# A change to a kernel

A Trainium2 kernel in raw Bass. Each change is traced through the code before it is run; then its result is given, and at the end why.

## The inputs

From the reference program:

~~~python
D_MODEL = 1024
BATCH = 1
SEQ = 256
DEPTH = 2
GRID_W = 64
CTX_LEN = 256
EPS = 1e-6
D_FF = 2816
LRU_WIDTH = 512
LRU_HEADS = 8
LRU_HEAD_DIM = LRU_WIDTH // LRU_HEADS
CONV_WIDTH = 4
CONV_LEFT = 2
RG_C = 8.0
MLP_GROUPS = 4
MLP_GROUP_DIM = 128
MLP_WIDTH = MLP_GROUPS * MLP_GROUP_DIM
CHUNK = 128
ROWS_PER_CHUNK = CHUNK // GRID_W
MIX_WIDTH = LRU_WIDTH + MLP_WIDTH
IN_PROJ_WIDTH = 2 * LRU_WIDTH + 2 * MLP_WIDTH
N_MOD = 9
kernel_name = "hybrid_rglru_chunkmlp_macaron_dit"
_drawn_inputs = setup_inputs
def setup_inputs(seed: int = 0) -> dict:
    key = jax.random.key(seed)
    ks = jax.random.split(key, 32)
    f32 = jnp.float32
    def nrm(k, shape, s):
        return jax.random.normal(k, shape, f32) * s
    def gain(k, shape):
        return 1.0 + 0.02 * jax.random.normal(k, shape, f32)
    u = jax.random.uniform(ks[20], (DEPTH, 2, LRU_WIDTH), f32, minval=0.9, maxval=0.999)
    a0 = u ** (1.0 / RG_C)
    lru_lambda = jnp.log(a0) - jnp.log1p(-a0)
    return {
        "x": nrm(ks[0], (BATCH, SEQ, D_MODEL), 1.0),
        "c": nrm(ks[1], (BATCH, D_MODEL), 1.0),
        "ctx": nrm(ks[2], (BATCH, CTX_LEN, D_MODEL), 1.0),
        "c_ctx": nrm(ks[3], (D_MODEL,), 1.0),
        "w_ada": nrm(ks[4], (DEPTH, D_MODEL, N_MOD * D_MODEL), 0.5 * D_MODEL ** -0.5),
        "b_ada": nrm(ks[5], (DEPTH, N_MOD * D_MODEL), 0.02),
        "ffn1_norm_g": gain(ks[6], (DEPTH, D_MODEL)),
        "ffn1_w_in": nrm(ks[7], (DEPTH, D_MODEL, 2 * D_FF), D_MODEL ** -0.5),
        "ffn1_w_out": nrm(ks[8], (DEPTH, D_FF, D_MODEL), D_FF ** -0.5),
        "mix_norm_g": gain(ks[9], (DEPTH, D_MODEL)),
        "w_in_mix": nrm(ks[10], (DEPTH, D_MODEL, IN_PROJ_WIDTH), D_MODEL ** -0.5),
        "lru_conv_w": nrm(ks[11], (DEPTH, CONV_WIDTH, LRU_WIDTH), CONV_WIDTH ** -0.5),
        "lru_conv_b": nrm(ks[12], (DEPTH, LRU_WIDTH), 0.02),
        "lru_w_r": nrm(ks[13], (DEPTH, 2, LRU_HEADS, LRU_HEAD_DIM, LRU_HEAD_DIM), LRU_HEAD_DIM ** -0.5),
        "lru_b_r": nrm(ks[14], (DEPTH, 2, LRU_WIDTH), 0.02),
        "lru_w_i": nrm(ks[15], (DEPTH, 2, LRU_HEADS, LRU_HEAD_DIM, LRU_HEAD_DIM), LRU_HEAD_DIM ** -0.5),
        "lru_b_i": nrm(ks[16], (DEPTH, 2, LRU_WIDTH), 0.02),
        "lru_lambda": lru_lambda,
        "sgu_norm_g": gain(ks[17], (DEPTH, MLP_WIDTH)),
        "sgu_w": nrm(ks[18], (DEPTH, MLP_GROUPS, CHUNK, CHUNK), CHUNK ** -0.5),
        "sgu_b": nrm(ks[19], (DEPTH, MLP_GROUPS, CHUNK), 0.02),
        "w_out_mix": nrm(ks[21], (DEPTH, MIX_WIDTH, D_MODEL), MIX_WIDTH ** -0.5),
        "ffn2_norm_g": gain(ks[22], (DEPTH, D_MODEL)),
        "ffn2_w_in": nrm(ks[23], (DEPTH, D_MODEL, 2 * D_FF), D_MODEL ** -0.5),
        "ffn2_w_out": nrm(ks[24], (DEPTH, D_FF, D_MODEL), D_FF ** -0.5),
        "final_norm_g": gain(ks[25], (D_MODEL,)),
    }
def setup_inputs(seed=0):
    import zlib
    import numpy as np
    out = dict(_drawn_inputs(seed))
    spreads = {}
    factors = {'ffn1_norm_g': 8.0,
     'mix_norm_g': 3.915,
     'lru_b_r': 37.353,
     'lru_b_i': 32.555,
     'sgu_norm_g': 8.0,
     'sgu_b': 8.0,
     'ffn2_norm_g': 8.0,
     'final_norm_g': 7.949,
     'lru_conv_b': 3.174}
    for name, (base, spread) in spreads.items():
        noise = np.random.default_rng([zlib.crc32(name.encode()), seed]).standard_normal(out[name].shape)
        drawn = base * np.exp(spread * noise) if base else spread * noise
        out[name] = __import__('jax').numpy.asarray(drawn.astype(out[name].dtype))
    for name, factor in factors.items():
        out[name] = (out[name] * factor).astype(out[name].dtype)
    return out
~~~

## The kernel

This version passes the check below. Parts that the changes do not touch are left out, as marked.

~~~python
from contextlib import ExitStack
import numpy as np
import concourse.bass as bass
from concourse import mybir
F32 = mybir.dt.float32
F32R = mybir.dt.float32r
ACT = mybir.ActivationFunctionType
ALU = mybir.AluOpType
AX_X = mybir.AxisListType.X
P = 128
D = 1024
KD = D // P
SEQ = 256
T = 512
DFF = 2816
KF = DFF // P
DEPTH = 2
LT = 4
NMOD = 9
EPS = 1e-6
RING = 4
SLOT = 8 * P
UP_SLOTS = 2 * KF
DOWN_SLOTS = 24
IN_SLOTS = 16
OUT_SLOTS = 8
LAYER_SLOTS = 2 * (UP_SLOTS + DOWN_SLOTS) + IN_SLOTS + OUT_SLOTS
SLOTS = DEPTH * LAYER_SLOTS
ADA_ORDER = [(0, 2), (0, 3), (0, 4), (0, 5), (0, 6), (0, 7), (0, 8), (1, 0), (1, 1), (1, 2),
             (1, 3), (1, 4), (1, 5), (1, 6), (1, 7), (1, 8)]
assert sorted(ADA_ORDER) == [(l, m) for l in range(DEPTH) for m in range(NMOD)][2:]
UP_MODS = {(0, 0): 4, (0, 1): 4, (1, 0): 4, (1, 1): 0}
DOWN_MODS = {(0, 0): 2, (0, 1): 1, (1, 0): 1, (1, 1): 0}
RING_FROM = 4
GATE_LAG = 3
GATE_HIGH_AT = (1, 2, 5, 7)
GATE_LOW_AT = (0, 1, 5, 7)
SIDE = 3
SWEEP_LAG = 2
X_PIECES = 4
WARM_UP = 8
HEAD_AHEAD = 3
ADA_RING = 2
LAT0 = 112
Y_ORDER = [(0, 1, 2, 3, 4, 5, 6, 7), (0, 1, 2, 4, 5, 6, 7, 3)]
C_CVEC = 0
C_BADA = C_CVEC + KD * 2
C_GAIN = C_BADA + DEPTH * NMOD * KD
C_CONV = C_GAIN + (DEPTH * 3 + 1) * KD
C_BR = C_CONV + DEPTH * 5 * LT
C_BI = C_BR + DEPTH * 2 * LT
C_LAM = C_BI + DEPTH * 2 * LT
C_SGU = C_LAM + DEPTH * 2 * LT
N_PAR = C_SGU + DEPTH * LT
# ... lines 55 to 77 left out
AT = schedule()
def build(nc, x_t, params, head_w, ada_w, weights, gate_w, sgu_w, sgu_b, out):
    with ExitStack() as ctx:
        def sb(name, shape, dt=F32, scope=ctx):
            return scope.enter_context(nc.sbuf_tensor(name, shape, dt))
        def sem(name):
            return ctx.enter_context(nc.semaphore(name))
        res = sb("res", [P, KD, T])
        with ExitStack() as down_scope:
            down_acc = [sb(f"down_acc{i}", [P, 2, D], F32, down_scope) for i in range(2)]
        z_hi = sb("z_hi", [P, KD, T], F32R)
        z_lo = sb("z_lo", [P, KD, T], F32R)
        raw = sb("raw", [P, RING, SLOT])
        w_hi = sb("w_hi", [P, RING, SLOT], F32R)
        w_lo = sb("w_lo", [P, RING, SLOT], F32R)
        ada_raw = sb("ada_raw", [P, ADA_RING, D])
        bd = ada_raw.rearrange("p r (b c) -> p (r b) c", c=P)
        sel = sb("sel", [P, 2, 32])
        ada_turned = sb("ada_turned", [P, 2 * KD, 32])
        scr = sb("scr", [P, 3, T])
# ... lines 98 to 100 left out
        gates = sb("gates", [P, DEPTH * 3, KD, 2])
        par = sb("par", [P, N_PAR])
        c_cols = sb("c_cols", [P, KD, 32])
        ident = sb("ident", [P, P])
        ones = sb("ones", [P, P])
        lam_t = sb("lam_t", [P, 6, DEPTH * 2 * LT])
        half_b = sb("half_b", [P, 2, DEPTH * 2 * LT])
        tok = sb("tok", [P, 4])
        tokr = sb("tokr", [P, 4])
        mhalf = sb("mhalf", [P, 4])
        bn6 = sb("bn6", [P, 4, 6])
        bn2 = sb("bn2", [P, 4, 2])
        warm = sb("warm", [P, 1])
        base_gain = sb("base_gain", [P, KD])
        with ExitStack() as head_scope:
            ada_head = sb("ada_head", [P, KD, KD * 2 * P], F32, head_scope)
            head_sq = sb("head_sq", [P, KD, T], F32, head_scope)
        with ExitStack() as up_scope:
            sb("up_h_hi", [P, KF - 4, T], F32, up_scope)
# ... lines 120 to 132 left out
        def over(name):
            with ExitStack() as scope:
                return sb(name, [P, SLOT], F32R, scope)
# ... lines 136 to 155 left out
        v_n = sb("v_n", [P, 4, 512])
        with ExitStack() as gate_scope:
            bd_high = sb("bd_high", [P, 16, P], F32R, gate_scope)
        y_sgu = sb("y_sgu", [P, LT, T])
        xpad = sb("xpad", [P, 2, 2, SEQ + 3])
        xc = sb("xc", [P, LT, T])
        bd_low = sb("bd_low", [P, 16, P], F32R)
        ws = sb("ws", [P, LT, P])
        bs = sb("bs", [P, LT, P])
        bank = [ctx.enter_context(nc.psum_tensor(f"bank{i}", [P, 512], F32)) for i in range(8)]
        pa, po, p_ada, p_misc = bank[0:4], bank[4:6], bank[6], bank[7]
        x_bank = pa[0:3] + po[1:2]
        def ss_bank(n, s):
            return ((po[0], pa[3]) if n == 0 else (p_misc, po[0]))[s]
        def spread_bank(n, s):
            return ((po[1], pa[3]) if n == 0 else (po[1], p_misc))[s]
        raw_in = [sem(f"raw_in{i}") for i in range(RING)]
        ada_in = [sem(f"ada_in{i}") for i in range(ADA_RING)]
        hi_ready, lo_ready, slot_done = sem("hi_ready"), sem("lo_ready"), sem("slot_done")
# ... lines 175 to 179 left out
        par_in, out_done, mix_in, bd_in = sem("par_in"), sem("out_done"), sem("mix_in"), sem("bd_in")
        const_ready, cvec_ready = sem("const_ready"), sem("cvec_ready")
        prepped, pool_chain, dve_chain, act_chain = sem("prepped"), sem("pool_chain"), sem("dve_chain"), sem("act_chain")
        silu_ready, hid_ready = sem("silu_ready"), sem("hid_ready")
        hid_hi_ready, hid_lo_ready = sem("hid_hi_ready"), sem("hid_lo_ready")
        res_ready, sq_ready, sqsum_ready = sem("res_ready"), sem("sq_ready"), sem("sqsum_ready")
        lat_done, res_lat_ready, sq_lat_ready = sem("lat_done"), sem("res_lat_ready"), sem("sq_lat_ready")
        total_ready = sem("total_ready")
        ss_done, var_ready, rstd_ready = sem("ss_done"), sem("var_ready"), sem("rstd_ready")
        bcast_done = sem("bcast_done")
        gain_ready, base_gain_ready = sem("gain_ready"), sem("base_gain_ready")
        zt_ready, z_hi_ready, z_ready = sem("zt_ready"), sem("z_hi_ready"), sem("z_ready")
        copy_ready, xc_ready, gate_mm = sem("copy_ready"), sem("xc_ready"), sem("gate_mm")
        split_hi_ready, split_lo_ready = sem("split_hi_ready"), sem("split_lo_ready")
        ti_ready, exp_ready = sem("ti_ready"), sem("exp_ready")
        sqrt_ready, scan_ready = sem("sqrt_ready"), sem("scan_ready")
        gelu_ready, vvar_ready, vrstd_ready = sem("gelu_ready"), sem("vvar_ready"), sem("vrstd_ready")
        vn_ready, spatial_mm, zz_ready = sem("vn_ready"), sem("spatial_mm"), sem("zz_ready")
        y_ready, y_hi_ready, y_lo_ready = sem("y_ready"), sem("y_hi_ready"), sem("y_lo_ready")
        lam_ready, bd_zero, pad_zero = sem("lam_ready"), sem("bd_zero"), sem("pad_zero")
        block = ctx.enter_context(nc.Block())
        COLS = (slice(0, SEQ), slice(SEQ, T))
        LATENT, CONTEXT, BOTH = (COLS[0], COLS[0]), (COLS[1], COLS[1]), (slice(0, T), slice(0, T))
        ALONE = (COLS[0], slice(LAT0, LAT0 + SEQ))
        def all_of(n_streams):
            return BOTH if n_streams == 2 else ALONE
        def y_of(l):
            return (y_hi_alone, y_lo_alone, COLS[0]) if l == DEPTH - 1 else (y_hi, y_lo, slice(0, T))
        def y_count(l, k):
            return KD * l + Y_ORDER[l].index(k) + 1
        def row_cols(n, s):
            return COLS[s] if streams(dft(n)) == 2 else ALONE[1]
        HID0 = 2
        MODS0 = 1
        HID_LO0 = 1
        def dft(n):
            return SEQ if n >= 5 else T
        def gate_banks(l, u):
            return pa[2:4] if l == DEPTH - 1 and u % 2 else [p_ada, p_misc]
        def streams(width):
            return 1 if width == SEQ else 2
        def halves(n):
            return sum(streams(dft(i)) for i in range(n))
        def ring_piece(at, t):
            m, k = divmod(t - at["first"], KD)
            return (at["mod"] + m, k) if 0 <= m < at["mods"] else None
        def ring_full(at, t):
            m, k = divmod(t - at["first"], KD)
            if k or not 1 <= m <= at["mods"] or (m % 2 and m < at["mods"]):
                return ()
            return range(at["mod"] + (m - 1) // 2 * 2, at["mod"] + m)
        def acc_count(mod, k, st):
            return mod * 2 * (KD - 1) + (k - 1) * 2 + st + 1
        def acc_of(at, mod):
            return (down_acc if at["first"] == 0 else up_acc)[(mod - at["mod"]) % 2]
        def pieces(n):
            both = range(streams(dft(n)))
            return [(k, s) for k in range(KD) for s in both] if n == 0 else [(k, s) for s in both for k in range(KD)]
        def z_piece(n, k, s):
            return KD * halves(n) + pieces(n).index((k, s)) + 1
        def split_rows(n):
            return () if n == 0 or streams(dft(n)) == 1 else (6, 7) if n % 3 == 2 else (7,)
        def split_before(n):
            return sum(len(split_rows(i)) for i in range(n))
        def pool_sums(n):
            return sum(6 if len(split_rows(i)) < 2 else 5 for i in range(1, n + 1))
        def tail_bank(d, s, n):
            if n % 3 == 2 and d < 2:
                return (p_ada, p_misc)[d]
            if n == 3 * DEPTH - 1 and d in (4, 5):
                return pa[d - 4]
            return po[d % 2] if s == 0 or d not in split_rows(n) else pa[3] if d == KD - 1 else p_ada
        @block.sync
        def _(sp):
            def slot_dma(s, r):
                if isinstance(s, int) and s >= SLOTS:
                    return
                if not isinstance(s, int) or s >= RING:
                    sp.wait_ge(lo_ready, s - (RING - 1))
                src = weights[s] if isinstance(s, int) else weights[bass.ds(s, 1)].rearrange("a p n -> p (a n)")
                sp.dma_start(raw[:, r, :], src).then_inc(raw_in[r], 16)
            def piece_dma(at, t):
# ... lines 262 to 266 left out
                if u >= ADA_RING:
# ... lines 268 to 270 left out
                    else:
                        sp.wait_ge(acc_done, acc_count(m, kk, 1))
                sp.dma_start(ada_raw[:, u % ADA_RING, :], ada_w[u]).then_inc(ada_in[u % ADA_RING], 16)
            def stage(base):
                def body(i):
                    for q in range(4):
                        slot_dma(base + 8 + i * 4 + q, q)
                return body
            def run(body, n, peel):
                if n - peel > 0:
                    with sp.Fori(0, n - peel) as i:
                        body(i)
                for i in range(n - peel, n):
                    body(i)
            for i in range(X_PIECES):
                rows = slice(i * KD // X_PIECES, (i + 1) * KD // X_PIECES)
                sp.dma_start(res[:, rows, :], x_t[:, rows, :]).then_inc(x_in[i], 16)
                if i == 1:
                    sp.dma_start(par[:], params).then_inc(par_in, 16)
            slot_dma(0, 0)
            for k in range(KD):
                sp.dma_start(ada_head[:, k, :], head_w[k]).then_inc(head_in[k], 16)
                if k in (0, 1, 5):
                    q = {0: 1, 1: 2, 5: 3}[k]
# ... lines 295 to 297 left out
            for l in range(DEPTH):
                for f in range(2):
# ... lines 300 to 308 left out
                    for t in range(DOWN_SLOTS):
                        piece_dma(down, t + ADA_RING)
                        slot_dma(down["slot"] + 8 + t, t % RING)
                        if f == 0 and t == KD * down["mods"]:
                            sp.wait_ge(acc_done, acc_count(down["mod"] + down["mods"] - 1, KD - 1, 1))
                            for a in range(2):
                                sp.dma_start(bd[64 * a:64 * a + 64, :, 64 * a:64 * a + 64], gate_w[l, a]).then_inc(bd_in, 16)
                    if f == 0:
                        sp.wait_ge(slot_done, down["slot"] + DOWN_SLOTS)
                        sp.dma_start(ws[:], sgu_w[l]).then_inc(mix_in, 16)
                        sp.dma_start(bs[:], sgu_b[l].partition_broadcast(P)).then_inc(mix_in, 16)
                        body = stage(AT[l, "in"]["slot"])
                        run(body, IN_SLOTS // 4, 0)
                        sp.wait_ge(slot_done, AT[l, "out"]["slot"])
                        if l == 0:
                            sp.wait_ge(split_lo_ready, LT)
                        for i in range(2):
                            body(IN_SLOTS // 4 + i)
            for k in range(0, KD, 2):
                sp.wait_ge(zt_ready, KD * halves(3 * DEPTH) + k + 2)
                sp.dma_start(out[:, k:k + 2, :], res[:, k:k + 2, 0:SEQ]).then_inc(out_done, 16)
            sp.wait_ge(out_done, 16 * KD // 2)
        @block.tensor
        def _(pe):
            def product(bank, blk, r, x_hi, x_lo, k, part, start, stop, ahead=None):
                c = slice(blk * P, (blk + 1) * P)
                to, at = part
                high, low = (w_hi[:, r, c], w_lo[:, r, c]) if ahead is None else (ahead_hi[ahead][:, c], ahead_lo[ahead][:, c])
                for i, (w, x) in enumerate(((high, x_hi), (high, x_lo), (low, x_hi))):
                    m = pe.matmul(bank[:, to], w, x[:, k, at], start=start and i == 0,
                                  stop=stop and i == 2, skip_group_check=True)
                return m
            def ring_sum(at, t):
# ... lines 342 to 346 left out
                for i, mod in enumerate(full):
                    w = acc_of(at, mod).rearrange("p s (b j i) -> p s b j i", b=KD, j=4)
                    for st in range(2):
                        for j in range(4):
                            m = pe.matmul(p_ada[32 * j:32 * j + 32, i * 256:i * 256 + 256], sel[:, st, :], w[:, st, :, j, :],
                                          start=(st == 0), stop=(st == 1), tile_position=(0, 32 * j))
                m.then_inc(acc_read, len(full))
            def sums(dst, src, s, start, stop):
                for j in range(2):
                    m = 2 * s + j
                    mm = pe.matmul(dst[:, j:j + 1], scr[:, src, m * P:(m + 1) * P], ones[:, 0:1],
                                   start=start and j == 0, stop=stop, skip_group_check=True)
                return mm
            def spread(dst, s):
                for j in range(2):
                    m = 2 * s + j
                    mm = pe.matmul(dst[:, m * P:(m + 1) * P], tokr[:, m:m + 1].to_broadcast([P, P]), ident[:],
                                   start=True, stop=True)
                return mm
            def throwaway(n, bank, width=P):
                for i in range(n):
                    pe.matmul(bank[:, 0:width].rearrange("p (m j) -> p m j", j=P), ident[:],
                              ident[:].unsqueeze(1).to_broadcast([P, width // P, P]), start=True, stop=True)
            def norm_sums(n, s):
                if n == 0:
                    pe.wait_ge(const_ready, 1)
                    pe.wait_ge(head_sum, KD - 1)
                    sums(ss_bank(n, s), 2, s, True, True).then_inc(ss_done, 1)
                    return
                if split_rows(n):
                    pe.wait_ge(res_ready, HID0 + KD * n - len(split_rows(n)))
                    pe.wait_ge(total_ready, 2 * (n - 1) + s + 1)
                    sums(ss_bank(n, s), 2, s, True, True).then_inc(ss_done, 1)
                    return
                pe.wait_ge(sqsum_ready, pool_sums(n))
                pe.wait_ge(res_ready, HID0 + KD * n - 1)
                sums(ss_bank(n, s), 2, s, True, False)
                pe.wait_ge(sq_ready, KD * (n + 1))
                sums(ss_bank(n, s), 1, s, False, True).then_inc(ss_done, 1)
            def norm_spread(n, s):
                pe.wait_ge(rstd_ready, halves(n) + s + 1)
                spread(spread_bank(n, s), s).then_inc(bcast_done, 1)
            def norm(n):
                norm_sums(n, 0)
                if n < 3 * DEPTH:
                    throwaway(4, pa[SIDE])
                norm_spread(n, 0)
                if n < 3 * DEPTH:
                    throwaway(6, pa[SIDE])
            def head_unit(b):
                if b >= 2:
                    pe.wait_ge(head_turned, b - 1)
                pe.wait_ge(head_in[b], 16)
                w = ada_head[:, b, :].rearrange("p (k m j i) -> p k m j i", k=KD, m=2, j=4)
                for k in range(KD):
                    for j in range(4):
                        m = pe.matmul((p_ada, p_misc)[b % 2][32 * j:32 * j + 32, 0:64], c_cols[:, k, :], w[:, k, :, j, :],
                                      start=(k == 0), stop=(k == KD - 1), tile_position=(0, 32 * j))
                m.then_inc(head_mm, 1)
            def first_slots(n, base, banks):
                if n == 0:
                    def swept(k, q):
                        if not 0 <= k < KD:
                            return
                        if k == 0:
                            pe.wait_ge(lo_ready, base + q + 1)
                        pe.wait_ge(z_ready, z_piece(n, k, 1))
                        m = product(banks[q], k, q, z_hi, z_lo, k, BOTH, k == 0, k == KD - 1)
                        if k == KD - 1:
                            m.then_inc(slot_done, 1)
# ... lines 417 to 465 left out
                def slot(i, p):
                    q = p % 4
                    j2 = at["ffn"] * KF + i * 2 + p // 2
                    pe.wait_ge(lo_ready, at["slot"] + i * 4 + p + 1)
                    if q % 2 == 0:
                        pe.wait_ge(hid_ready, HID0 - 1 + j2)
                    for k in range(KD):
                        m = product(pa[q], k, q, z_hi, z_lo, k, part, k == 0, k == KD - 1)
                    m.then_inc(slot_done, 1)
# ... lines 475 to 599 left out
                def block(d, k):
                    ahead = d - 4 if l == DEPTH - 1 and 4 <= d < 7 else None
                    return product(tail_bank(d, 0, n), k, d % RING, high, low, k, (cols, cols), k == order[0], k == order[-1], ahead)
                def begin(d):
                    pe.wait_ge(lo_ready, at["slot"] + 1 + d)
                    if d in (2, 3):
                        pe.wait_ge(zz_ready, 4 * l + d + 1)
                    elif l == DEPTH - 1 and d in (4, 5):
                        pe.wait_ge(y_ready, y_count(l, d))
                    elif l == DEPTH - 1:
                        pe.wait_ge(res_ready, HID0 - 3 + at["tile"] + d)
                    else:
                        pe.wait_ge(res_ready, HID0 - 1 + at["tile"] + d)
                def slot(d):
                    begin(d)
                    for k in order:
                        m = block(d, k)
                    m.then_inc(slot_done, 1)
# ... lines 618 to 680 left out
        def _(act):
            def split_hi(s, r):
                if isinstance(s, int) and s >= SLOTS:
                    return
                if isinstance(s, int):
                    act.wait_ge(raw_in[r], 16 * (s // RING + 1))
                act.activation(w_hi[:, r, :], raw[:, r, :], ACT.Copy).then_inc(hi_ready, 1)
            def square_free(d, n):
                if n and d >= 3 and d <= 1 + pool_sums(n) - pool_sums(n - 1):
                    act.wait_ge(sqsum_ready, pool_sums(n - 1) + d - 2)
            def square(d, n):
                w = dft(n)
                square_free(d, n)
                if n:
                    act.wait_ge(res_ready, HID0 + KD * (n - 1) + d + 1)
                dst = head_sq[:, d, :] if n == 0 else scr[:, 2 if d == 0 else d % 2, 0:w]
                act.activation(dst, res[:, d, 0:w], ACT.Square).then_inc(sq_ready, 1)
            def square_half(d, n, s):
                if s == 0:
                    act.wait_ge(sqsum_ready, pool_sums(n - 1) + d - 2)
                    act.wait_ge(res_lat_ready, split_before(n) + split_rows(n).index(d) + 1)
                else:
                    act.wait_ge(res_ready, HID0 + KD * (n - 1) + d + 1)
                act.activation(scr[:, d % 2, COLS[s]], res[:, d, COLS[s]], ACT.Square).then_inc(
                    sq_ready if s else sq_lat_ready, 1)
            def by_gain(d):
                g = C_GAIN + 3 * DEPTH * KD + d
                act.activation(res[:, d, 0:SEQ], res[:, d, 0:SEQ], ACT.Copy, scale=par[:, g:g + 1]).then_inc(gain_ready, 1)
            def norm(n, base):
                if n == 3 * DEPTH:
                    return
                def z_high(k, s):
                    act.wait_ge(zt_ready, z_piece(n, k, s))
                    act.activation(z_hi[:, k, row_cols(n, s)], scr[:, k % 3, COLS[s]], ACT.Identity,
                                   bias=n_shift[:, n, k, s:s + 1]).then_inc(z_hi_ready, 1)
                if not split_rows(n):
                    for k, s in pieces(n):
                        z_high(k, s)
                        if n == 0 and s == 1:
                            for q in {0: (2,), 6: (3,)}.get(k, ()):
                                split_hi(q, q)
                        if n == 0 and s == 1 and k == 4:
                            act.wait_ge(lam_ready, 1)
                            act.activation(lam_t[:, 1, :], lam_t[:, 0, :], ACT.Exp, scale=-1.0).then_inc(lam_ready, 1)
                    if n == 0:
                        act.activation(warm[:], ones[:, 0:1], ACT.Silu)
                    return
                def weight(q):
                    act.wait_ge(slot_done, base - 3 + q)
                    split_hi(base + q, q)
                for d in split_rows(n):
                    square_half(d, n, 0)
                if split_rows(n)[0] == 7:
                    weight(1)
                    z_high(0, 0)
                    z_high(1, 0)
                    weight(2)
                    z_high(2, 0)
                    z_high(3, 0)
                    square_half(7, n, 1)
                else:
                    weight(2)
                    square_half(6, n, 1)
                    for k in range(4):
                        z_high(k, 0)
                    square_half(7, n, 1)
                for k in range(4, KD):
                    z_high(k, 0)
                weight(3)
                for k in range(KD):
                    z_high(k, 1)
            def ring_acts(at, t):
                row = ring_piece(at, t)
                if row is not None and row[1] == 0:
                    mod = row[0]
                    act.wait_ge(ada_in[0], 16 * (mod * KD // ADA_RING + 1))
                    if mod >= 2:
                        act.wait_ge(acc_read, mod - 1)
                    for st in range(2):
                        act.activation(acc_of(at, mod)[:, st, :], ada_raw[:, 0, :], ACT.Copy,
                                       scale=c_cols[:, 0, st:st + 1]).then_inc(acc_first, 1)
            def up_stage(l, f):
                at = AT[l, "up", f]
                w = dft(3 * l + 2 * f)
                for t in range(UP_SLOTS):
# ... lines 766 to 769 left out
                    if q % 2 == 0:
                        act.activation(scr[:, q // 2, 0:w], pa[q][:, 0:w], ACT.Silu).then_inc(silu_ready, 1)
                    else:
                        act.wait_ge(hid_ready, HID0 + 1 + j)
                        act.activation(h_hi[:, jj, all_of(streams(w))[1]], scr[:, 2, 0:w], ACT.Copy).then_inc(hid_hi_ready, 1)
                    ring_acts(at, t)
            def down_stage(l, f):
                at = AT[l, "down", f]
                n = 3 * l + 2 * f + 1
                for q in range(DOWN_SLOTS - (3 if split_rows(n) else 0)):
                    act.wait_ge(slot_done, at["slot"] + q + 1)
                    if q == DOWN_SLOTS - 1:
                        square(KD - 1, n)
                    split_hi(at["slot"] + q + 4, q % 4)
                    if q % 3 == 2 and q < DOWN_SLOTS - 1:
                        square(q // 3, n)
                    if q % 3 == 2 and n == 3 * DEPTH:
                        act.wait_ge(sq_ready, KD * n + q // 3 + 1)
                        by_gain(q // 3)
                    ring_acts(at, q)
                norm(n, at["slot"] + DOWN_SLOTS)
            def gate_hi(t):
                if t >= 2:
                    act.wait_ge(gate_mm, 2 * (t - 1))
                act.wait_ge(xc_ready, t + 1)
                act.activation(xc_high[:, t % 2, :], xc[:, t, :], ACT.Copy).then_inc(split_hi_ready, 1)
            def weight_ahead(slot, i):
                act.wait_ge(raw_in[i], 16 * (slot // RING + 1))
                if i > 0:
                    act.wait_ge(scan_ready, 4 * (DEPTH - 1) + 3)
                act.activation(ahead_hi[i][:], raw[:, i, :], ACT.Copy).then_inc(hi_ready, 1)
            def in_stage(l):
                at = AT[l, "in"]
                wl = SEQ if l == DEPTH - 1 else T
                ns = wl // SEQ
                if l == 0:
                    act.wait_ge(bd_in, 32)
                    act.wait_ge(bd_zero, 1)
                    for t in range(LT):
                        act.activation(bd_high[:, t::LT, :], bd[:, t::LT, :], ACT.Copy).then_inc(split_hi_ready, 1)
                for q in range(IN_SLOTS):
                    act.wait_ge(slot_done, at["slot"] + q + 1)
                    kind, t = q // 4, q % 4
                    if kind == 0:
# ... lines 814 to 818 left out
                        act.activation(xpad[:, t % 2, :, 2:2 + SEQ], x_bank[t].rearrange("p (s n) -> p s n", s=2),
                                       ACT.Copy).then_inc(copy_ready, 1)
                    if kind == 2:
                        act.activation(gl[:, t, 0:wl], po[t % 2][:, 0:wl], ACT.Copy).then_inc(copy_ready, 1)
                    if l == 0 and q == GATE_HIGH_AT[0]:
                        gate_hi(0)
# ... lines 825 to 922 left out
        def _(dve):
            chain = [0]
            def link(ins):
                chain[0] += 1
                ins.then_inc(dve_chain, 1)
                dve.wait_ge(dve_chain, chain[0])
            def split_lo(s, r):
                if isinstance(s, int) and s >= SLOTS:
                    return
                dve.wait_ge(hi_ready, s + 1)
                dve.tensor_tensor(w_lo[:, r, :], raw[:, r, :], w_hi[:, r, :].bitcast(F32), ALU.subtract).then_inc(lo_ready, 1)
            def ada_turn(mod, n):
                dve.wait_ge(mods_ready, MODS0 + mod)
                dve.transpose(ada_turned[:, 0:n * KD, :].rearrange("p b r -> p (b r)"), p_ada[:, 0:n * 256]).then_inc(turned, n)
                dve.wait_ge(turned, mod + n)
                dve.tensor_copy(mods[:, mod * KD:(mod + n) * KD, :], ada_turned[:, 0:n * KD, 0:2]).then_inc(mods_ready, n)
            def residual(n, d, s, ready):
                if d == 0 and s == 0:
                    dve.wait_ge(prepped, 2 * n - 1)
                m = dve.scalar_tensor_tensor(res[:, d, COLS[s]], tail_bank(d, s, n)[:, COLS[s]], gates[:, n - 1, d, s:s + 1],
                                             res[:, d, COLS[s]], ALU.mult, ALU.add)
                if ready is not None:
                    m.then_inc(ready, 1)
            def add_square(n, d):
                w = dft(n)
                dve.wait_ge(sq_ready, KD * n + d + 1)
                if d > 1:
                    dve.wait_ge(sqsum_ready, pool_sums(n - 1) + d - 1)
                dve.tensor_tensor(scr[:, 2, 0:w], scr[:, 2, 0:w], scr[:, d % 2, 0:w], ALU.add).then_inc(sqsum_ready, 1)
            def residual_row(n, d):
                both = streams(dft(n)) == 2
                residual(n, d, 0, None if both else res_ready)
                if both:
                    residual(n, d, 1, res_ready)
            def norm(n, base):
                w = dft(n)
                if n == 0:
                    for d in range(1, KD):
# ... lines 961 to 963 left out
                        dve.tensor_tensor(scr[:, 2, :], head_sq[:, 0, :] if d == 1 else scr[:, 2, :], head_sq[:, d, :],
                                          ALU.add).then_inc(head_sum, 1)
                def variance(s):
                    dve.wait_ge(ss_done, halves(n) + s + 1)
                    dve.tensor_scalar(tok[:, 2 * s:2 * s + 2], ss_bank(n, s)[:, 0:2], 1.0 / D, EPS,
                                      ALU.mult, ALU.add).then_inc(var_ready, 1)
                def total(s):
                    rows = split_rows(n)
                    dve.wait_ge(sqsum_ready, pool_sums(n))
                    for i, d in enumerate(rows):
                        dve.wait_ge(sq_ready if s else sq_lat_ready, KD * n + d + 1 if s else split_before(n) + i + 1)
                        m = dve.tensor_tensor(scr[:, 2, COLS[s]], scr[:, 2, COLS[s]], scr[:, d % 2, COLS[s]], ALU.add)
                        if d == rows[-1]:
                            m.then_inc(total_ready, 1)
                        else:
                            link(m)
                for i, d in enumerate(split_rows(n)):
                    dve.wait_ge(lat_done, split_before(n) + i + 1)
                    residual(n, d, 0, res_lat_ready)
                if split_rows(n):
                    total(0)
                if n == 0:
                    split_lo(0, 0)
                variance(0)
                if n == 0:
                    variance(1)
                if split_rows(n) == (6, 7):
                    dve.wait_ge(slot_done, base - 1)
                    residual(n, 6, 1, res_ready)
                    split_lo(base + 2, 2)
                elif split_rows(n):
                    split_lo(base + 1, 1)
                if 0 < n < 3 * DEPTH:
                    dve.wait_ge(prepped, 2 * n)
                if n == 3 * DEPTH:
                    dve.wait_ge(bcast_done, halves(n) + 1)
                    for k in range(0, KD, 2):
                        dve.wait_ge(gain_ready, k + 2)
                        dve.tensor_tensor(res[:, k:k + 2, 0:w], res[:, k:k + 2, 0:w],
                                          po[1][:, 0:w].unsqueeze(1).to_broadcast([P, 2, w]), ALU.mult).then_inc(zt_ready, 2)
                    return
                def scaled(k, s):
                    if k >= 3:
                        dve.wait_ge(z_ready, z_piece(n, k - 3, s))
                    bank = spread_bank(n, s)
                    dve.wait_ge(bcast_done, halves(n) + s + 1)
                    dve.scalar_tensor_tensor(scr[:, k % 3, COLS[s]], res[:, k, COLS[s]], n_gain[:, n, k, s:s + 1],
                                             bank[:, COLS[s]], ALU.mult, ALU.mult).then_inc(zt_ready, 1)
                def z_low(k, s):
                    dve.wait_ge(z_hi_ready, z_piece(n, k, s))
                    dve.scalar_tensor_tensor(z_lo[:, k, row_cols(n, s)], scr[:, k % 3, COLS[s]], n_shift[:, n, k, s:s + 1],
                                             z_hi[:, k, row_cols(n, s)].bitcast(F32), ALU.add, ALU.subtract).then_inc(z_ready, 1)
# ... lines 1016 to 1079 left out
            def ring_turn(at, t):
                full = ring_full(at, t - 1)
                if full:
                    dve.wait_ge(acc_read, full[-1] + 1)
                    ada_turn(full[0], len(full))
# ... lines 1085 to 1110 left out
            def down_stage(l, f):
                at = AT[l, "down", f]
                n = 3 * l + 2 * f + 1
                for q in range(DOWN_SLOTS - (3 if split_rows(n) else 0)):
                    ring_turn(at, q)
                    ring_adds(at, q)
                    dve.wait_ge(slot_done, at["slot"] + q + 1)
                    if q % 3 == 2:
                        residual_row(n, q // 3)
                    if q < DOWN_SLOTS - 1:
                        split_lo(at["slot"] + q + 4, q % 4)
                norm(n, at["slot"] + DOWN_SLOTS)
            def conv(l, t):
                dve.wait_ge(copy_ready, 8 * l + t + 1)
                if t == 0:
                    dve.wait_ge(pad_zero, l + 1)
                o = xc[:, t, :].rearrange("p (s n) -> p s n", s=2)
                c = C_CONV + l * 5 * LT + t
                for k in (0, 1, 3):
                    m = dve.scalar_tensor_tensor(o, xpad[:, t % 2, :, k:k + SEQ], par[:, c + k * LT:c + k * LT + 1], o,
                                                 ALU.mult, ALU.add)
                    if k < 3:
                        link(m)
                m.then_inc(xc_ready, 1)
            def gate_lo(t):
                dve.wait_ge(split_hi_ready, LT + t + 1)
                dve.tensor_tensor(xc_low[:, t % 2, :], xc[:, t, :], xc_high[:, t % 2, :].bitcast(F32),
                                  ALU.subtract).then_inc(split_lo_ready, 1)
            def coefficients(l, u):
                r = u % 4
                dve.wait_ge(ti_ready, 8 * l + u + 1)
                link(dve.scalar_tensor_tensor(l_bx[:, r, :], l_bx[:, r, :], 1.0, xc[:, u // 2, :], ALU.add, ALU.mult))
                dve.wait_ge(exp_ready, 8 * l + u + 1)
                dve.wait_ge(act_chain, 2 * (8 * l + u) + 2)
                link(dve.scalar_tensor_tensor(l_q[:, r, :], l_a[:, r, :], 1.0, l_bx[:, r, :], ALU.add, ALU.mult))
# ... lines 1146 to 1162 left out
            def spatial_gate(l, g, wl):
                m4 = wl // P
                dve.wait_ge(spatial_mm, 4 * l + g + 1)
                src = (p_ada, p_misc, po[0], po[1])[g][:, 0:wl].rearrange("p (m j) -> p m j", j=P)
                o = y_sgu[:, g, 0:wl].rearrange("p (m j) -> p m j", j=P)
                c = C_SGU + l * LT + g
                if g == 0:
                    dve.wait_ge(mix_in, 32 * (l + 1))
                dve.scalar_tensor_tensor(o, src, par[:, c:c + 1], bs[:, g, :].unsqueeze(1).to_broadcast([P, m4, P]),
                                         ALU.mult, ALU.add).then_inc(zz_ready, 1)
            def y_full(l, k, wl):
                if k < 4:
                    dve.wait_ge(gelu_ready, 4 * l + k + 1)
                    dve.wait_ge(scan_ready, 4 * l + k + 1)
                    y, factor = y_lru, gl[:, k, 0:wl]
                else:
                    dve.wait_ge(zz_ready, 4 * l + k - 3)
                    y, factor = y_sgu, pa[k - 4][:, 0:wl]
                dve.tensor_tensor(y[:, k % 4, 0:wl], y[:, k % 4, 0:wl], factor, ALU.mult).then_inc(y_ready, 1)
            def y_low(l, k, wl):
                src = y_lru if k < 4 else y_sgu
                high, low, cols = y_of(l)
                dve.wait_ge(y_hi_ready, y_count(l, k))
                dve.tensor_tensor(low[:, k, cols], src[:, k % 4, 0:wl], high[:, k, cols].bitcast(F32),
                                  ALU.subtract).then_inc(y_lo_ready, 1)
            def weight_ahead(slot, i):
                dve.wait_ge(hi_ready, slot + 1)
                dve.tensor_tensor(ahead_lo[i][:], raw[:, i, :], ahead_hi[i][:].bitcast(F32), ALU.subtract).then_inc(lo_ready, 1)
            def tail(l, wl):
                base = AT[l, "in"]["slot"]
                def out_lo(i):
                    dve.wait_ge(slot_done, base + 13 + i)
                    split_lo(base + 16 + i, i)
# ... lines 1196 to 1284 left out
                    def output_row(d):
                        dve.wait_ge(slot_done, at["slot"] + d + 1)
                        residual_row(n, d)
# ... lines 1288 to 1311 left out
            def lam_abs():
                dve.wait_ge(par_in, 16)
                link(dve.tensor_scalar(lam_t[:, 0, :], lam, -1.0, None, ALU.mult))
                dve.tensor_tensor(lam_t[:, 0, :], lam_t[:, 0, :], lam, ALU.max).then_inc(lam_ready, 1)
# ... lines 1316 to 1322 left out
                for c in range(15, 1, -2):
                    link(dve.scalar_tensor_tensor(lam_t[:, 3, :], lam_t[:, 3, :], 1.0 / c, lam_t[:, 2, :], ALU.add, ALU.mult))
                link(dve.scalar_tensor_tensor(lam_t[:, 3, :], lam_t[:, 3, :], 1.0, lam_t[:, 1, :], ALU.add, ALU.mult))
                link(dve.tensor_scalar(lam_t[:, 0, :], lam, -1.0, 0.0, ALU.mult, ALU.max))
                link(dve.scalar_tensor_tensor(lam_t[:, 3, :], lam_t[:, 3, :], 2.0, lam_t[:, 0, :], ALU.mult, ALU.add))
                dve.tensor_scalar(lam_t[:, 4, :], lam_t[:, 3, :], 2.0, None, ALU.mult)
                dve.tensor_scalar(lam_t[:, 5, :], lam_t[:, 3, :], -4.0, None, ALU.mult)
                dve.tensor_scalar(half_b[:, 0, :], par[:, C_BR:C_BR + DEPTH * 2 * LT], 0.5, None, ALU.mult)
                dve.tensor_scalar(half_b[:, 1, :], par[:, C_BI:C_BI + DEPTH * 2 * LT], 0.5, None, ALU.mult).then_inc(lam_ready, 1)
            dve.memset(mhalf[:], -0.5).then_inc(hid_ready, HID0)
            dve.memset(bn2[:], 0.0).then_inc(res_ready, HID0)
            dve.memset(bn6[:], 0.0).then_inc(hid_lo_ready, HID_LO0)
            norm(0, 0)
            for l in range(DEPTH):
                up_stage(l, 0)
                down_stage(l, 0)
                in_stage(l)
                out_stage(l)
                up_stage(l, 1)
                down_stage(l, 1)
        @block.gpsimd
        def _(pool):
            chain = [0]
            def link(ins):
                chain[0] += 1
                ins.then_inc(pool_chain, 1)
                pool.wait_ge(pool_chain, chain[0])
            def bias_of(l, m):
                c = C_BADA + (l * NMOD + m) * KD
                return par[:, c:c + KD].unsqueeze(2).to_broadcast([P, KD, 2])
            def prep_norm(l, i):
                n = 3 * l + i
                at = [ADA_ORDER.index((l, 3 * i + j)) for j in range(2)]
                pool.wait_ge(mods_ready, MODS0 + max(at) + 1)
                a, b = at[0] * KD, at[1] * KD
                pool.tensor_tensor(n_shift[:, n, :, :], mods[:, a:a + KD, :], bias_of(l, 3 * i), ALU.add)
                link(pool.tensor_tensor(n_gain[:, n, :, :], mods[:, b:b + KD, :], bias_of(l, 3 * i + 1), ALU.add))
                link(pool.tensor_scalar(n_gain[:, n, :, :], n_gain[:, n, :, :], 1.0, None, ALU.add))
                g = C_GAIN + n * KD
                pool.tensor_tensor(n_gain[:, n, :, :], n_gain[:, n, :, :],
                                   par[:, g:g + KD].unsqueeze(2).to_broadcast([P, KD, 2]), ALU.mult).then_inc(prepped, 1)
            def prep_gate(l, i):
                n = 3 * l + i
                at = ADA_ORDER.index((l, 3 * i + 2))
                pool.wait_ge(mods_ready, MODS0 + at + 1)
                a = at * KD
                link(pool.tensor_tensor(gates[:, n, :, :], mods[:, a:a + KD, :], bias_of(l, 3 * i + 2), ALU.add))
                pool.tensor_scalar(gates[:, n, :, :], gates[:, n, :, :], 1.0 if i == 1 else 0.5, None,
                                   ALU.mult).then_inc(prepped, 1)
            def norm(n):
                w = dft(n)
                for d in range(1, 1 + pool_sums(n) - pool_sums(n - 1) if n not in (0, 3 * DEPTH - 1) else 1):
                    pool.wait_ge(sq_ready, KD * n + d + 1)
                    if d > 1:
                        pool.wait_ge(sqsum_ready, pool_sums(n - 1) + d - 1)
                    pool.tensor_tensor(scr[:, 2, 0:w], scr[:, 2, 0:w], scr[:, d % 2, 0:w], ALU.add).then_inc(sqsum_ready, 1)
                for s in range(streams(w)):
                    m = slice(2 * s, 2 * s + 2)
                    pool.wait_ge(var_ready, halves(n) + s + 1)
                    pool.tensor_tensor(tokr[:, m], tok[:, m], mhalf[:, m], ALU.pow).then_inc(rstd_ready, 1)
            def in_stage(l):
                m4 = (SEQ if l == DEPTH - 1 else T) // P
                pool.wait_ge(vvar_ready, l + 1)
                link(pool.tensor_scalar(tok[:, 0:m4], bn2[:, 0:m4, 1], EPS, None, ALU.add))
                link(pool.tensor_tensor(tokr[:, 0:m4], tok[:, 0:m4], mhalf[:, 0:m4], ALU.pow))
                link(pool.tensor_tensor(tok[:, 0:m4], bn2[:, 0:m4, 0], tokr[:, 0:m4], ALU.mult))
                pool.tensor_scalar(tok[:, 0:m4], tok[:, 0:m4], -1.0, None, ALU.mult).then_inc(vrstd_ready, 1)
            def zero_blocks(l):
                pool.wait_ge(slot_done, AT[l, "in"]["slot"])
                pool.memset(xpad[:, :, :, 0:2], 0.0)
                pool.memset(xpad[:, :, :, 2 + SEQ:3 + SEQ], 0.0).then_inc(pad_zero, 1)
                pool.wait_ge(pad_zero, l + 1)
                link(pool.memset(bd[0:64, :, 64:P], 0.0))
                pool.memset(bd[64:P, :, 0:64], 0.0).then_inc(bd_zero, 1)
                pool.wait_ge(bd_zero, l + 1)
# ... lines 1398 to 1424 left out
    def columns(w):
        n = w.shape[1] // P
        return w.reshape(KD, P, n, P).transpose(2, 1, 0, 3).reshape(n, P, SLOT)
# ... lines 1428 to 1439 left out
def _columns(a):
    a = np.asarray(a)
    return a.reshape(-1, P).T
def kernel(**inputs):
# ... lines 1444 to 1467 left out
    args = [nc.dram_tensor(k, v.shape, F32, kind="ExternalInput").ap() for k, v in arrays.items()]
    out = nc.dram_tensor("out", (P, KD, SEQ), F32, kind="ExternalOutput").ap()
# ... lines 1470 to 1473 left out
~~~

## The check

Each version is built for the chip and then run in the instruction-level simulator with its race detector on. The run must end, and the outputs must be finite and agree with the reference within bounds. A version can fail by a data race, a semaphore race, a deadlock, NaN or inf, wrong values, a read of memory that it has not written, or a refusal by the build. The simulator fills memory that was never written with NaN and refuses most reads of bytes that still belong to an earlier tile.

## Change 1, to the kernel above

~~~diff
--- before.py
+++ after.py
@@ -41,6 +41,8 @@
 WARM_UP = 8
 HEAD_AHEAD = 3
 ADA_RING = 2
+OUT_PIECES = (slice(0, 1), slice(1, 3), slice(3, 6))
+OUT_LAST = slice(6, 8)
 LAT0 = 112
 Y_ORDER = [(0, 1, 2, 3, 4, 5, 6, 7), (0, 1, 2, 4, 5, 6, 7, 3)]
 C_CVEC = 0
@@ -85,6 +87,8 @@
         res = sb("res", [P, KD, T])
         with ExitStack() as down_scope:
             down_acc = [sb(f"down_acc{i}", [P, 2, D], F32, down_scope) for i in range(2)]
+        with ExitStack() as end_scope:
+            final = sb("final", [P, KD, SEQ], F32, end_scope)
         z_hi = sb("z_hi", [P, KD, T], F32R)
         z_lo = sb("z_lo", [P, KD, T], F32R)
         raw = sb("raw", [P, RING, SLOT])
@@ -107,7 +111,8 @@
         half_b = sb("half_b", [P, 2, DEPTH * 2 * LT])
         tok = sb("tok", [P, 4])
         tokr = sb("tokr", [P, 4])
-        mhalf = sb("mhalf", [P, 4])
+        mhalf = sb("mhalf", [P, 8])
+        eps = mhalf[:, 4:5]
         bn6 = sb("bn6", [P, 4, 6])
         bn2 = sb("bn2", [P, 4, 2])
         warm = sb("warm", [P, 1])
@@ -162,6 +167,7 @@
         bd_low = sb("bd_low", [P, 16, P], F32R)
         ws = sb("ws", [P, LT, P])
         bs = sb("bs", [P, LT, P])
+        inverse = scr[:, 0, SEQ:T]
         bank = [ctx.enter_context(nc.psum_tensor(f"bank{i}", [P, 512], F32)) for i in range(8)]
         pa, po, p_ada, p_misc = bank[0:4], bank[4:6], bank[6], bank[7]
         x_bank = pa[0:3] + po[1:2]
@@ -188,6 +194,7 @@
         ss_done, var_ready, rstd_ready = sem("ss_done"), sem("var_ready"), sem("rstd_ready")
         bcast_done = sem("bcast_done")
         gain_ready, base_gain_ready = sem("gain_ready"), sem("base_gain_ready")
+        inverse_ready, final_ready, final_last_ready = sem("inverse_ready"), sem("final_ready"), sem("final_last_ready")
         zt_ready, z_hi_ready, z_ready = sem("zt_ready"), sem("z_hi_ready"), sem("z_ready")
         copy_ready, xc_ready, gate_mm = sem("copy_ready"), sem("xc_ready"), sem("gate_mm")
         split_hi_ready, split_lo_ready = sem("split_hi_ready"), sem("split_lo_ready")
@@ -324,10 +331,14 @@
                             sp.wait_ge(split_lo_ready, LT)
                         for i in range(2):
                             body(IN_SLOTS // 4 + i)
-            for k in range(0, KD, 2):
-                sp.wait_ge(zt_ready, KD * halves(3 * DEPTH) + k + 2)
-                sp.dma_start(out[:, k:k + 2, :], res[:, k:k + 2, 0:SEQ]).then_inc(out_done, 16)
-            sp.wait_ge(out_done, 16 * KD // 2)
+            def out_dma(rows):
+                sp.dma_start(out[:, rows, :], final[:, rows, :]).then_inc(out_done, 16)
+            for i, rows in enumerate(OUT_PIECES):
+                sp.wait_ge(final_ready, i + 1)
+                out_dma(rows)
+            sp.wait_ge(final_last_ready, 1)
+            out_dma(OUT_LAST)
+            sp.wait_ge(out_done, 16 * (len(OUT_PIECES) + 1))
         @block.tensor
         def _(pe):
             def product(bank, blk, r, x_hi, x_lo, k, part, start, stop, ahead=None):
@@ -708,6 +719,10 @@
                 act.activation(res[:, d, 0:SEQ], res[:, d, 0:SEQ], ACT.Copy, scale=par[:, g:g + 1]).then_inc(gain_ready, 1)
             def norm(n, base):
                 if n == 3 * DEPTH:
+                    act.wait_ge(ss_done, halves(n) + 1)
+                    act.activation(tok[:, 0:2], ss_bank(n, 0)[:, 0:2], ACT.Sqrt, bias=eps, scale=1.0 / D).then_inc(var_ready, 1)
+                    act.wait_ge(bcast_done, halves(n) + 1)
+                    act.activation(inverse, spread_bank(n, 0)[:, 0:SEQ], ACT.Copy).then_inc(inverse_ready, 1)
                     return
                 def z_high(k, s):
                     act.wait_ge(zt_ready, z_piece(n, k, s))
@@ -783,6 +798,8 @@
                     split_hi(at["slot"] + q + 4, q % 4)
                     if q % 3 == 2 and q < DOWN_SLOTS - 1:
                         square(q // 3, n)
+                    if n == 3 * DEPTH and q == 5:
+                        act.activation(warm[:], ones[:, 0:1], ACT.Sqrt)
                     if q % 3 == 2 and n == 3 * DEPTH:
                         act.wait_ge(sq_ready, KD * n + q // 3 + 1)
                         by_gain(q // 3)
@@ -984,7 +1001,11 @@
                     total(0)
                 if n == 0:
                     split_lo(0, 0)
-                variance(0)
+                if n == 3 * DEPTH:
+                    dve.wait_ge(var_ready, halves(n) + 1)
+                    dve.reciprocal(tokr[:, 0:2], tok[:, 0:2]).then_inc(rstd_ready, 1)
+                else:
+                    variance(0)
                 if n == 0:
                     variance(1)
                 if split_rows(n) == (6, 7):
@@ -997,10 +1018,11 @@
                     dve.wait_ge(prepped, 2 * n)
                 if n == 3 * DEPTH:
                     dve.wait_ge(bcast_done, halves(n) + 1)
-                    for k in range(0, KD, 2):
-                        dve.wait_ge(gain_ready, k + 2)
-                        dve.tensor_tensor(res[:, k:k + 2, 0:w], res[:, k:k + 2, 0:w],
-                                          po[1][:, 0:w].unsqueeze(1).to_broadcast([P, 2, w]), ALU.mult).then_inc(zt_ready, 2)
+                    for rows in OUT_PIECES:
+                        dve.wait_ge(gain_ready, rows.stop)
+                        dve.tensor_tensor(final[:, rows, :], res[:, rows, 0:w],
+                                          spread_bank(n, 0)[:, 0:w].unsqueeze(1).to_broadcast([P, rows.stop - rows.start, w]),
+                                          ALU.mult).then_inc(final_ready, 1)
                     return
                 def scaled(k, s):
                     if k >= 3:
@@ -1329,7 +1351,8 @@
                 dve.tensor_scalar(lam_t[:, 5, :], lam_t[:, 3, :], -4.0, None, ALU.mult)
                 dve.tensor_scalar(half_b[:, 0, :], par[:, C_BR:C_BR + DEPTH * 2 * LT], 0.5, None, ALU.mult)
                 dve.tensor_scalar(half_b[:, 1, :], par[:, C_BI:C_BI + DEPTH * 2 * LT], 0.5, None, ALU.mult).then_inc(lam_ready, 1)
-            dve.memset(mhalf[:], -0.5).then_inc(hid_ready, HID0)
+            dve.memset(eps, EPS)
+            dve.memset(mhalf[:, 0:4], -0.5).then_inc(hid_ready, HID0)
             dve.memset(bn2[:], 0.0).then_inc(res_ready, HID0)
             dve.memset(bn6[:], 0.0).then_inc(hid_lo_ready, HID_LO0)
             norm(0, 0)
@@ -1376,6 +1399,13 @@
                     if d > 1:
                         pool.wait_ge(sqsum_ready, pool_sums(n - 1) + d - 1)
                     pool.tensor_tensor(scr[:, 2, 0:w], scr[:, 2, 0:w], scr[:, d % 2, 0:w], ALU.add).then_inc(sqsum_ready, 1)
+                if n == 3 * DEPTH:
+                    pool.wait_ge(gain_ready, OUT_LAST.stop)
+                    pool.wait_ge(inverse_ready, 1)
+                    pool.tensor_tensor(final[:, OUT_LAST, :], res[:, OUT_LAST, 0:w],
+                                       inverse.unsqueeze(1).to_broadcast([P, OUT_LAST.stop - OUT_LAST.start, w]),
+                                       ALU.mult).then_inc(final_last_ready, 1)
+                    return
                 for s in range(streams(w)):
                     m = slice(2 * s, 2 * s + 2)
                     pool.wait_ge(var_ready, halves(n) + s + 1)
~~~

### Trace

1. The diff, hunk by hunk.
 - Constants: `OUT_PIECES` covers rows 0, 1-2 and 3-5; `OUT_LAST` covers rows 6-7.
 - `final` [P, 8, 256] F32 is allocated in a scope that closes before `z_hi`.
 - `mhalf` grows from 4 to 8 columns, and `eps` is column 4.
 - `inverse` is a view of `scr[:, 0, 256:512]`.
 - Three semaphores are added: `inverse_ready`, `final_ready`, `final_last_ready`.
 - sync: four stores from `final` replace four stores from `res`.
 - scalar: for n = 6, a Sqrt from PSUM into `tok`, then a copy of the spread bank into `inverse`. A warming Sqrt is added at q = 5.
 - vector: `reciprocal` into `tokr`, then three products into `final`; the initial memset is split in two.
 - gpsimd: for n = 6, a product for rows 6-7, then a return before the pow loop.

2. `final`: whose bytes are these? `down_acc` takes 2 x 2 x 1024 x 4 = 16 KiB and is released. `final` takes 8 x 256 x 4 = 8 KiB at the same start and is released. `z_hi` then takes 8 x 512 x 4 = 16 KiB there. So `final` lies over the lower half of `z_hi`, with no growth.
 The last use of `z_hi` as the normalised operand is the last up stage (n = 5). The tensor engine reads it and increments `slot_done`. The vector engine has waited on every down-stage `slot_done` before `norm(6)`. The gpsimd product waits on `inverse_ready`, which follows `bcast_done`, a later tensor-engine matmul; the Trainium skill's TensorE page states that matmuls complete in program order. The vector engine's own `z_hi` reads fed `z_ready`, on which those matmuls waited. Both writers of `final` are therefore ordered after the old contents.

3. Is `final` covered exactly once? The vector engine writes 0:1, 1:3, 3:6 and gpsimd writes 6:8, which are disjoint and total eight rows. sync waits `final_ready` 1, 2, 3 and then `final_last_ready` 1. Four stores give 4 x 16 = 64, equal to the last wait `16 * (len(OUT_PIECES) + 1)`.

4. Does any wait lose its increment? `zt_ready` loses its final eight increments. Their printed waiter was the removed sync loop, and `z_high` runs only for n < 6.
 `halves(6)` is 5 x 2 + 1 = 11. The scalar engine waits `ss_done` 12 and raises `var_ready` to 12. The vector engine waits 12 and raises `rstd_ready` to 12, which `norm_spread(6, 0)` awaits. The gpsimd return skips its old wait and increment together, so no double increment arises. Earlier increments precede the twelfth through the sums and spreads of norm 5. This counting closes.

5. Sqrt operands: `ss_bank(6, 0)` is `p_misc`, read as [P, 2], with `scale=1.0 / D` and an SBUF [P, 1] bias. `dve.memset(eps, EPS)` writes that bias at the start, and many vector-to-scalar waits follow. The result is sqrt(sum / 1024 + 1e-6), and its reciprocal matches the old power of -0.5. Scalar reads of PSUM are legal. The earlier gpsimd reads of `tok` fed `rstd_ready`, and the spread of norm 5 read `tokr` before its `bcast_done`, so both buffers are free.
 The printed uses of `mhalf` stay inside columns 0:4, which still receive -0.5.

6. `inverse`: does a square for n = 6 reach columns 256:512? `dft(6)` is 256, so `square` writes `scr[:, ..., 0:256]` and the gpsimd additions use the same columns. The upper half of row 0 was last used in printed code by stages of width 512, before norm 5. The copy fills all 256 columns before `inverse_ready`, and gpsimd waits for it. Both inputs and the output of that gpsimd product are in SBUF, so its lack of PSUM access does not matter.

7. `gain_ready`: `by_gain` runs at q = 2, 5, ..., 23, since `split_rows(6)` is empty and all 24 slots are looped. The values are 1 to 8. The vector engine needs 1, 3 and 6; gpsimd needs 8. All eight precede the scalar engine's `norm(6)` call on its own queue, so nothing waits in a circle. The warming Sqrt writes only `warm`.

8. Who reads the spread bank, and when? `spread_bank(6, 0)` is `po[1]`. The tensor engine writes columns 0:256 and increments `bcast_done` to 12.
 The scalar engine then executes:
 `act.wait_ge(bcast_done, halves(n) + 1)`
 `act.activation(inverse, spread_bank(n, 0)[:, 0:SEQ], ACT.Copy)`
 The vector engine executes:
 `dve.wait_ge(bcast_done, halves(n) + 1)`
 then, for the first piece, `dve.wait_ge(gain_ready, 1)` and a product whose second input is `spread_bank(n, 0)[:, 0:w]`.
 Is there a later wait that separates them? On the vector side, `gain_ready` 1 came from row 0 at q = 2. The second piece needs 3 and the third 6, all reached before the spread; in fact 8 precedes the scalar engine's Sqrt. On the scalar side, nothing but `bcast_done` stands before the copy. `inverse_ready` is awaited by gpsimd alone, not by the vector engine. Both engines are released by the same increment.

9. Is that harmless because both only read? The bytes cannot change underneath either reader, so an ordinary data hazard is absent. However, the Trainium skill's PSUM page states that two engines on the same bank and 32-partition quadrant at once raise a collision, explicitly including a scalar read with a vector read, and that colliding readers mostly get wrong data. Both accesses span all 128 partitions and the same 256 columns of `po[1]`, hence all four quadrants. The vector engine makes three products over 256, 512 and 768 elements, so its first read and the single copy start from one event and overlap. The old code had only the vector engine reading this bank after the spread.

10. Other banks: the scalar Sqrt reads `p_misc` after `ss_done`, while the vector engine waits on `var_ready`; no printed second user appears there. The last residual read of `po[1]` (d = 7) precedes square 7, the sums and the spread, so the tensor write is ordered. The left-out parts of `norm` and `down_stage` show no further waits here and are not guessed at.

11. Weighing: counts, coverage, aliasing, engine access and arithmetic hold. The one open place is the unordered pair of reads of `po[1]`, released together by `bcast_done` 12. It is a bank conflict by the hardware rule, met at the end of the run on essentially every schedule. What remains uncertain is whether the check reports two reads as a conflict; if it does not, nothing else found would stop the version. The forecast is a failure by a PSUM bank conflict, with moderate confidence.

Verdict before the run: it fails with a data race (chance of passing: 45 in 100).

### Result

The version failed with a data race.

~~~text
PsumBankConflict: PSUM bank conflict (core 0): DVE READ(bank5) and the earlier Activation READ(bank5) both use PSUM bank 5, partitions 0-31, and nothing orders them: the earlier instruction is Activation instruction #836 and engine DVE is only synchronized with Activation instructions through #835.
Prior Instruction I-11148 : ACT Activation wait:S[bcast_done]>=12 out=[dt.float32@scr_set+256:[[1536, 128], [1, 256]]] in=[dt.float32@bank5_set:[[512, 128], [1, 256]], 0, 1, 0] func=ActivationFunctionType.Copy  update:S[inverse_ready]++1
Current Instruction I-14218 : DVE TensorTensor wait:S[gain_ready]>=1 out=[dt.float32@final_set:[[2048, 128], [1, 256]]] in=[dt.float32@res_set:[[4096, 128], [1, 256]], dt.float32@bank5_set:[[512, 128], [1, 256]]] op=AluOpType.mult  update:S[final_ready]++1
~~~

## Trying a fix

Steps 8 and 9 found this. Bank5 is `po[1]`; Activation #836 is the copy raising `inverse_ready`, and the DVE product waits only for `bcast_done` 12 and `gain_ready` 1. The repair can order the two reads; `inverse_ready` already marks the copy's end, and DVE can wait for it.

~~~diff
--- before.py
+++ after.py
@@ -1019,4 +1019,5 @@
                 if n == 3 * DEPTH:
                     dve.wait_ge(bcast_done, halves(n) + 1)
+                    dve.wait_ge(inverse_ready, 1)
                     for rows in OUT_PIECES:
                         dve.wait_ge(gain_ready, rows.stop)
~~~

All three vector products now start after the scalar copy has completed, so no two engines read `po[1]` together. The copy depends on the vector engine only through the earlier `reciprocal`, so no circle of waits forms, and the single increment serves both waiters. What remains is a fault hidden until now, such as a use of the bytes under `final` in left-out code; that seems unlikely. Chance of passing: 88 in 100.

The patched version passed the check.

The run confirms that ordering the copy before the three vector products satisfies the check; the patched version was not run on a chip. The patch cures the fault and gives up starting those products beside the copy. A scalar wait for `final_ready` 3 before the copy would also order them. The cause's "waits only for" is false: `dve.wait_ge(var_ready, halves(n) + 1)` comes earlier, though it orders the scalar Sqrt and not the copy behind it. The forecast's "only through the earlier `reciprocal`" omits the residuals, which precede `ss_done`.

## Why change 1 failed

The deciding rule, in the message and on the Trainium skill's PSUM page, is that two engines may not use one bank and 32-partition quadrant unordered, reads against reads included. Before the change the vector engine alone read `po[1]` after this spread, so `bcast_done` was order enough.

A chip would be harmed where the reads overlap: an error is raised and the data read is mostly wrong. This kernel on a chip: not run.

The trace in hindsight. The forecast was right. Steps 8 and 9 decided it, and the result settles the doubt in step 11 whether two reads are reported.

Step 7 holds on a recount: in the printed code `gain_ready` rises in `by_gain` only, and q = 2, 5, ..., 23 gives eight. The patched version's pass bears out steps 3 and 4, since the run ended and its outputs agreed with the reference.

Step 10 was read from the printed code alone: the left-out lines show neither that there are further waits nor that there are none.

To carry over. When a change lets a second engine use a PSUM bank in the same 32-partition quadrant, even only to read, look for a wait that orders the two engines' accesses; a shared wait on the producer releases both and does not order one against the other.
